# A change to a kernel

A Trainium2 kernel in Tile. Each change is traced through the code before it is run; then its result is given, and at the end why.

## The inputs

From the reference program:

~~~python
D_MODEL = 1024
BATCH = 1
SEQ = 1024
DEPTH = 2
D_MIX = D_MODEL
A_HEADS = 4
A_HEAD_DIM = 64
A_WIDTH = A_HEADS * A_HEAD_DIM
CHUNK = 128
B_HEADS = 8
B_HEAD_DIM = 64
B_WIDTH = B_HEADS * B_HEAD_DIM
DILATED_PAIRS = ((128, 1), (512, 4), (2048, 16))
ROT_DIM = B_HEAD_DIM // 4
ROPE_THETA = 500000.0
C_WIDTH = D_MIX - A_WIDTH - B_WIDTH
SSM_GROUP = 16
SSM_GROUPS = C_WIDTH // SSM_GROUP
SSM_STATE = 64
DT_MIN = 0.001
DT_MAX = 0.1
PROJ_WIDTH = 2 * A_WIDTH + 3 * B_WIDTH + C_WIDTH
N_EXPERTS = 16
N_EXPERT_GROUPS = 4
EXPERTS_PER_GROUP = N_EXPERTS // N_EXPERT_GROUPS
TOP_K = 2
D_EXPERT = D_MODEL // 2
MOE_BLOCK = 128
ALPHA = (2.0 * DEPTH) ** 0.25
BETA = (8.0 * DEPTH) ** -0.25
LN_EPS = 1e-5
NEG_INF = -1e30
kernel_name = 'hybrid_gmlp_dilated_s5_moe_deepnorm'
~~~

The reference program's inputs, by name, type and shape:

~~~text
x: float32 [1, 1024, 1024]
c: float32 [1, 1024]
positions: int32 [1, 1024]
ada_w: float32 [2, 1024, 6144]
ada_b: float32 [2, 6144]
w_in: float32 [2, 1024, 2304]
gm_ln_g: float32 [2, 256]
gm_ln_b: float32 [2, 256]
gm_ws: float32 [2, 4, 128, 128]
gm_bs: float32 [2, 4, 128]
ssm_lam_re: float32 [2, 16, 64]
ssm_lam_im: float32 [2, 16, 64]
ssm_log_dt: float32 [2, 16]
ssm_b_re: float32 [2, 16, 64, 16]
ssm_b_im: float32 [2, 16, 64, 16]
ssm_c_re: float32 [2, 16, 16, 64]
ssm_c_im: float32 [2, 16, 16, 64]
ssm_d: float32 [2, 16, 16]
glu_w: float32 [2, 256, 256]
glu_b: float32 [2, 256]
w_out: float32 [2, 1024, 1024]
ln1_g: float32 [2, 1024]
ln1_b: float32 [2, 1024]
router_w: float32 [1024, 16]
router_bias: float32 [16]
exp_w_gate: float32 [2, 16, 1024, 512]
exp_w_up: float32 [2, 16, 1024, 512]
exp_w_down: float32 [2, 16, 512, 1024]
ln2_g: float32 [2, 1024]
ln2_b: float32 [2, 1024]
~~~

## The kernel

This version passes the check below. Parts that the changes do not touch are left out, as marked.

~~~python
import math
from contextlib import ExitStack
from types import SimpleNamespace
import concourse.bass as bass
import concourse.tile as tile
from concourse import mybir
F32 = mybir.dt.float32
F32R = mybir.dt.float32r
I32 = mybir.dt.int32
AF = mybir.ActivationFunctionType
OP = mybir.AluOpType
AX = mybir.AxisListType
# ... lines 13 to 15 left out
T, D, DEPTH = 1024, 1024, 2
NT = T // 128
GRP, CH, ST = 16, 16, 64
NE, FE = 16, 512
# ... lines 20 to 59 left out
    def __init__(self, at=None):
        self.at = at
def _aps(xs):
    return [x for x in xs if isinstance(x, bass.AP)]
# ... lines 64 to 72 left out
        f, fl, kind = getattr(self._e, name), self._fl, self._kind
# ... lines 74 to 77 left out
class Flow:
    def __init__(self):
        self.now, self.seq, self.idle = 0.0, 0, 0.0
        self.tasks, self.live, self.back, self.key = [], {}, {}, {}
        self.busy = {"act": 0.0, "dve": 0.0, "pool": 0.0, "sp": 0.0, "dma": 0.0}
        self.ready, self.last, self.loose, self.filled = {}, {}, set(), {}
        self.most, self.has, self.of = {}, {}, {}
    def _start(self, kind, ins, outs):
        t = 0.0
        for x in ins + outs:
# ... lines 88 to 91 left out
        for x in outs:
            n = x.tensor.name
            if n not in self.loose and x.space != DRAM:
                t = max(t, self.last.get(n, 0.0))
        return t
    def _done(self, kind, ins, outs, end):
        for x in ins + outs:
            n = x.tensor.name
            self.last[n] = max(self.last.get(n, 0.0), end)
# ... lines 101 to 116 left out
    def note(self, kind, op, a, k):
# ... lines 118 to 123 left out
        ins = [x for x in aps if not any(x is o for o in outs)]
        scalars = any(isinstance(k.get(s), bass.AP) for s in ("bias", "scale")) or (
            op == "tensor_scalar" and len(ins) > 1) or "accum_out" in k
        t = max(self.busy[kind], self._start(kind, ins, outs))
        t += self.cost(kind, op, aps, scalars)
        self.busy[kind] = t
        self._done(kind, ins, outs, t)
        return t
    def dma(self, q, out, in_, ins=()):
        n = out.tensor.name
        outs = [] if self.last.get(n, 0.0) and self.last[n] == self.ready.get(n, (0.0, ""))[0] == self.filled.get(n) else [out]
        t = max(self.busy[q], self._start(q, [in_, *ins], outs))
        self.busy[q] = t = t + {"sp": 0.06, "act": 0.06, "pool": 1.05}[q]
        size = min(x.shape[0] * _free(x) for x in (out, in_))
        self.busy["dma"] = t = max(self.busy["dma"], t + 0.6) + size * 4 / 345e3
        self._done("dma", [in_, *ins], [out], t + 1.6)
        self.filled[n] = self.last[out.tensor.name]
        return t + 1.8
    def pe(self, us, out, ins, first=True):
        t = max(self.now, self._start("pe", ins, [out] if first else []))
        self.idle += t - self.now
        self.now = t = t + us
        self._done("pe", ins, [out], t)
    def on(self, *xs):
        return ("until", max(self.ready[x.tensor.name][0] + 0.2 for x in xs))
    def spawn(self, gen, prio=0):
        t = {"g": gen, "p": prio, "n": self.seq, "at": 0.0, "need": None, "send": None, "done": Event()}
        self.seq += 1
        self.tasks.append(t)
        self.tasks.sort(key=lambda t: (t["p"], t["n"]))
        return t["done"]
    def free(self, *tiles):
        for t in tiles:
            n = t.tensor.name
            k = self.key.pop(n)
            g = self.of.pop(n, None)
            if g:
                self.has[g] -= 1
            self.live[k] -= 1
            self.back.setdefault(k, []).append(self.last.get(n, 0.0))
    def _slots(self, t):
        out = []
        for pl in t["need"][1]:
# ... lines 167 to 170 left out
            out += [(x, i, pl) for i, x in enumerate(sorted(b))]
# ... lines 172 to 183 left out
    def _grant(self, t):
        _, _, shape, dt, m = t["need"]
        got = []
        for at, i, pl in self._slots(t)[:m or 1]:
# ... lines 188 to 199 left out
            self.last[n] = at
            got.append(tl)
        t["send"] = got if m else got[0]
    def run(self, until):
        while any(e.at is None for e in until):
# ... lines 205 to 213 left out
            else:
                assert soon is not None, ["no task can go on"] + [
# ... lines 216 to 221 left out
    def _step(self, t):
# ... lines 223 to 236 left out
        elif r[0] != "go":
            t["need"] = r
RAWS, UNITS, CHUNK = 2, 6, 1024
class Unit:
    def __init__(self, src, pools, n=512, after=None):
        self.src, self.pools, self.n, self.after = src, pools, n, after
# ... lines 243 to 249 left out
class Trunk:
    def __init__(self, ctx, tc, I, out):
        self.tc, self.nc, self.I, self.out = tc, tc.nc, I, out
        fl = self.fl = Flow()
        self.free = fl.free
# ... lines 255 to 257 left out
        self.wp = ctx.enter_context(tc.tile_pool(name="w", bufs=1))
        self.ps = ctx.enter_context(tc.tile_pool(name="ps", bufs=1, space=PSUM))
        self.dp = ctx.enter_context(tc.tile_pool(name="dram", bufs=1, space=DRAM))
# ... lines 261 to 267 left out
    def tile(self, pool, shape, dt, tag, bufs, m=None):
        return ("tile", [(pool, tag, bufs)], shape, dt, m)
    def dma(self, out, in_, q="sp"):
        {"sp": self.nc.sync, "act": self.nc.scalar, "pool": self.nc.gpsimd}[q].dma_start(out, in_)
        return self.fl.dma(q, out, in_)
# ... lines 273 to 285 left out
        return self.dma(dst, bass.AP(tensor=row.tensor, offset=row.offset,
                                     ap=[[0, dst.shape[0]], [1, dst.shape[-1]]]), q)
    def pace(self, us, kind="dve"):
        while self.fl.busy[kind] > self.fl.now + us:
            yield ("until", self.fl.busy[kind] - us)
    def calm(self):
        return self.pace(self.slack)
# ... lines 293 to 295 left out
    def rstd(self, tp, var, n=1, steps=False):
        v = self.v
        mk = lambda s, dt=F32: tp.tile([128, n], dt, name="rs_" + s, tag=f"rs_{s}{n}", bufs=self.small if n == 1 else 3)
# ... lines 299 to 321 left out
    def stats(self, tp, xs, width, junk=None, steps=False, act=False):
        n, nb = len(xs), max(1, width // 512)
        mv = tp.tile([128, n, 2], F32, name="bn_m", tag=f"bn_m{n}", bufs=self.small if n == 1 else 3)
        for j, x in enumerate(xs):
            if junk is not None and (j or n == 1 or act):
                s = tp.tile([128, 2], F32, name="bn_a", tag="bn_a", bufs=self.small)
                self.a.activation(junk, x, AF.Copy, accum_out=s[:, 0:1])
                self.a.activation(s[:, 1:2], s[:, 0:1], AF.Copy, scale=-1.0 / (32 * D))
                self.a.activation(mv[:, j, 0:1], s[:, 0:1], AF.Copy, scale=1.0 / D)
                self.a.activation(junk, x, AF.Square, bias=s[:, 1:2], scale=1.0 / 32, accum_out=mv[:, j, 1:2])
                if steps:
                    yield ("until", self.fl.ready[mv.tensor.name][0])
                continue
            st = tp.tile([128, nb, 6], F32, name="bn_s", tag="bn_s", bufs=self.small)
            for k in range(nb):
                self.v.bn_stats(st[:, k], x[:, k * (width // nb):(k + 1) * (width // nb)])
            self.v.bn_aggr(mv[:, j], st.rearrange("p a b -> p (a b)"))
            if steps:
                yield ("until", self.fl.busy["dve"])
        rs = yield from self.rstd(tp, mv[:, :, 1], n, steps)
        return [(mv[:, j, 0:1], rs[:, j:j + 1]) for j in range(n)]
    def affine(self, dst, x, st, scale, shift, tmp):
        self.v.scalar_tensor_tensor(tmp, x, st[0], scale, op0=OP.subtract, op1=OP.mult)
        self.v.scalar_tensor_tensor(dst, tmp, st[1], shift, op0=OP.mult, op1=OP.add)
    def affine_by(self, dst, x, st, scale, shift, tp):
        nm = tp.tile([128, 1], F32, name="nm", tag="nm", bufs=self.small)
# ... lines 348 to 365 left out
    def tr4(self, pb, xs, perm=None):
        for k, x in enumerate(xs):
# ... lines 368 to 371 left out
    def consts(self):
# ... lines 373 to 376 left out
        self.small = 4
# ... lines 378 to 389 left out
        self.rope = self.loose(cp.tile([128, 2, NT, 8], F32, name="rope"))
# ... lines 391 to 417 left out
        self.dma(R, bass.AP(tensor=self.dist.tensor, offset=self.dist.offset, ap=[[1, 128], [1, T]]), "act")
# ... lines 419 to 507 left out
    def param_loads(self, tp):
        I = self.I
        R = tp.tile([32, 2, 64], F32, name="R")
        for l in range(DEPTH):
            for w, n in enumerate(("ssm_lam_re", "ssm_lam_im")):
# ... lines 513 to 517 left out
        pos = tp.tile([128, NT], I32, name="pos")
        self.dma(pos, I["positions"].rearrange("o (t p) -> p (o t)", p=128), "act")
        return R, L0, pos
    def ssm_params(self, tp, R, L0, pos):
# ... lines 522 to 545 left out
        posf = tp.tile([128, NT], F32, name="posf")
# ... lines 547 to 603 left out
    def ssm_loads(self, l, tp):
        I = self.I
        tl = lambda s, sh: tp.tile(sh, F32, name="s_" + s, tag="s_" + s, bufs=1)
        B, Cn, Ds = tl("B", [128, 2, 8, 16]), tl("Cn", [128, 2, 2, 64]), tl("Ds", [16, 16, 16])
        for c, (bn, cn) in enumerate((("ssm_b_re", "ssm_c_re"), ("ssm_b_im", "ssm_c_im"))):
# ... lines 609 to 614 left out
    def ssm_setup(self, l, tp, B, Cn, Ds):
        v = self.v
        tl = lambda s, sh: tp.tile(sh, F32, name="s_" + s, tag="s_" + s, bufs=1)
# ... lines 618 to 634 left out
    def ssm_quarter(self, l, q, tp, Bb, C, Ds):
        v, S = self.g if l == 0 and q % 2 else self.v, self.ssm[l][q]
        tl = lambda s, sh: self.tile(tp, sh, F32, "s_" + s, 2 - l if s in ("W", "t9") else 1)
        g2 = slice(q * 2, q * 2 + 2)
        G = slice(l * 8 + q * 2, l * 8 + q * 2 + 2)
# ... lines 640 to 656 left out
        at = [self.dma(S[:, 3].rearrange("p (c k n) -> p c k n", c=2, k=2),
                       CA[:, :, :, 1:9].rearrange("p a b c d -> p a b (c d)"))]
# ... lines 659 to 689 left out
        sh = [128, 2, 8, 16]
        ub = [self.turn[1][:, c, :, G].rearrange("p k g -> p g k")[:, :, :, None].to_broadcast(sh) for c in range(2)]
        lb = [self.turn[0][:, c, :, G].rearrange("p k g -> p g k")[:, :, None, :].to_broadcast(sh) for c in range(2)]
        yield from self.cmul(two(Ev), ub, lb, t9[:, :, :8], v)
# ... lines 694 to 699 left out
    def ada_first(self):
        I, n = self.I, 1024
        wsrc = I["ada_w"][0].rearrange("(p k) n -> k p n", k=8)
        ws, at = [], {}
        for k in range(8):
            ws.append(self.loose((yield ("tile", self.slots, [128, 2, n], F32, None))))
# ... lines 706 to 718 left out
        def spread(h, c):
            t, ev = self.bc["sc" if h else "sh"]
# ... lines 721 to 734 left out
        for h, cs in parts:
            pb = yield self.bank("AY", len(cs))
            for k in range(8):
# ... lines 738 to 745 left out
                yield ("go",)
# ... lines 747 to 758 left out
    def ada(self, chunks, before, late=3.0, pe=True):
        yield ("wait", before)
        I, cp = self.I, self.cp
# ... lines 762 to 825 left out
    def row(self, tp, src, tag):
        t, ev = tp.tile([128, D], F32, name=tag, tag=tag, bufs=1), Event()
        def g():
            ev.at = self.bcast_load(t, src)
            yield ("go",)
# ... lines 831 to 834 left out
            yield ("wait", before[0])
        for u in units:
            if u.after:
                yield ("wait", u.after)
            if isinstance(u, Whole):
                u.tile = yield ("tile", u.pools, [128, 2 * CHUNK], F32, None)
                self.dma(u.tile.rearrange("p (k n) -> p k n", n=u.n), u.src())
                u.ready.at = self.fl.on(u.tile)[1]
                continue
            u.raw = yield ("tile", self.raws + u.more, [128, CHUNK], F32, None)
            if u.after:
                u.tile = yield ("tile", u.pools, [128, 2, CHUNK], F32R, None)
            self.dma(u.raw.rearrange("p (k n) -> p k n", n=u.n), u.src())
            u.loaded.at = self.fl.on(u.raw)[1]
    def splitter(self, units, before):
        if before:
            yield ("wait", before[1])
        for u in units:
            if isinstance(u, Whole):
                continue
            yield ("wait", u.loaded)
            if u.hold:
                yield ("wait", u.hold)
            if u.scale:
                g, last = u.scale
                yield ("wait", g.ready)
                r = u.raw.rearrange("p (k n) -> p k n", n=u.n)
                self.v.tensor_mul(r, r, g.tile[:, None, :].to_broadcast([128, CHUNK // u.n, u.n]))
                if last:
                    self.free(g.tile)
            if u.tile is None:
                u.tile = yield ("tile", u.pools, [128, 2, CHUNK], F32R, None)
            u.ready.at = self.split(u.tile[:, 0], u.tile[:, 1], u.raw)
            self.free(u.raw)
            yield ("go",)
    def weights(self, units):
        b = self.queue[-1] if self.queue else None
        self.queue.append((self.fl.spawn(self.loader(units, b), 0), self.fl.spawn(self.splitter(units, b), 1)))
    def transpose_in(self, i, h, last=None):
        t = self.hT[i] = yield ("tile", self.slots, [128, 2, 8, 128], F32R, None)
        for q in range(2):
            if last:
                yield from last(q)
            pb = yield self.bank()
            self.tr4(pb, [h[:, (q * 4 + k) * 128:(q * 4 + k + 1) * 128] for k in range(4)])
            o = slice(q * 4, q * 4 + 4)
            self.split(t[:, 0, o], t[:, 1, o], pb.rearrange("p (k n) -> p k n", k=4))
            self.free(pb)
            yield ("go",)
        self.hT_ready[i].at = self.fl.on(t)[1]
    def enter(self, l, tiles, tp, bc):
        n = len(tiles)
        xs = yield self.tile(tp, [128, D], F32, "x", 4, n)
        for i, x in zip(tiles, xs):
            self.dma(x, self.I["x"][0, i * 128:i * 128 + 128])
        yield self.fl.on(*xs)
        hs, junk = xs, tp.tile([128, D], F32, name="junk", tag="junk", bufs=1)
        st = yield from self.stats(tp, xs, D, junk if n > 1 else None)
        if n == 1:
            x, (mean, rs) = xs[0], st[0]
            yield ("wait", bc["sc"][1])
            self.v.scalar_tensor_tensor(x, x, mean, bc["sc"][0], op0=OP.subtract, op1=OP.mult)
            def shift(q):
                w = slice(q * 512, q * 512 + 512)
                yield ("wait", self.half[0][q])
                self.v.scalar_tensor_tensor(x[:, w], x[:, w], rs, bc["sh"][0][:, w], op0=OP.mult, op1=OP.add)
                if q == 1 and not tiles[0]:
                    self.shifted.at = self.fl.now
                yield self.fl.on(x)
            yield from self.transpose_in(tiles[0], x, shift)
            self.free(x)
            return
        for k in ("sc", "sh"):
            yield ("wait", bc[k][1])
        for k, x in enumerate(xs):
            if n > 1:
                yield from self.pace(1.0)
            self.affine(hs[k], x, st[k], bc["sc"][0], bc["sh"][0], hs[k])
            yield ("go",)
        for k, i in enumerate(tiles):
# ... lines 915 to 951 stand in the diff
        return [Unit(lambda u=u: src[u][:, :, c0:c0 + n], [(self.wp, "wu", UNITS)], n) for u in range(8 // kc)]
    def project(self, sets, last=False):
        for i in range(NT):
            yield ("wait", self.hT_ready[i])
            x = self.hT[i]
            for units, n, after in sets:
                kc = CHUNK // n
                pb = yield self.bank("A")
                for j, u in enumerate(units):
                    yield ("wait", u.ready)
                    for k in range(kc):
                        kk = j * kc + k
                        self.mm3(pb[:, :n], x[:, 0, kk], x[:, 1, kk], u.part(0, k), u.part(1, k), kk == 0, kk == 7)
                    if i == NT - 1:
                        self.free(u.tile)
                    if j % 2:
                        yield ("go",)
                after(i, pb)
            if last:
                self.free(x)
    def gmlp_setup(self, l, tp):
        I, v = self.I, self.v
        g = self.gm = {}
        mk = lambda s, sh: tp.tile(sh, F32, name="gm_" + s, tag="gm_" + s)
        wt, bs, lg, lb = (mk(*a) for a in (("wt", [128, 4, 128]), ("bs", [128, 4]), ("lg", [128, 256]), ("lb", [128, 256])))
        ws = yield self.tile(tp, [128, 512], F32, "uv", 2)
        w4 = ws.rearrange("p (h s) -> p h s", h=4)
        self.dma(w4, I["gm_ws"][l].rearrange("h t s -> t h s"))
        self.dma(bs, I["gm_bs"][l].rearrange("h t -> t h"))
        self.bcast_load(lg, I["gm_ln_g"][l])
        self.bcast_load(lb, I["gm_ln_b"][l])
        yield self.fl.on(ws)
        pb = yield self.bank()
        self.tr4(pb, [w4[:, h] for h in range(4)])
        v.tensor_mul(wt, pb.rearrange("p (a b) -> p a b", a=4), self.upper[:, None, :].to_broadcast([128, 4, 128]))
        self.free(pb, ws)
        g.update(wt=wt, bs=bs, lg=lg, lb=lb)
        self.pa_open.at = self.fl.now
    def gmlp(self, l, i, pb):
        yield ("wait", self.pa_open)
        v, g, tp = self.v, self.gm, self.pa
        uv = yield self.tile(tp, [128, 512], F32, "uv", 2)
        self.a.activation(uv, pb, AF.Gelu_apprx_tanh)
        self.free(pb)
        vv = uv[:, 256:512]
        t = yield self.tile(tp, [128, 256], F32, "gt", 2)
        yield self.fl.on(uv)
        st = yield from self.stats(tp, [vv], 256)
        self.affine(vv, vv, st[0], g["lg"], g["lb"], t)
        yield self.fl.on(uv)
        p2 = yield self.bank()
        for h in range(4):
            self.mm(p2[:, h * 64:h * 64 + 64], g["wt"][:, h], vv[:, h * 64:h * 64 + 64], True, True, 0.12)
        v.tensor_add(t.rearrange("p (h e) -> p h e", h=4), p2[:, 0:256].rearrange("p (h e) -> p h e", h=4),
                     g["bs"][:, :, None].to_broadcast([128, 4, 64]))
        v.tensor_mul(t, t, uv[:, 0:256])
        self.free(p2, uv)
        yield self.fl.on(t)
        p3 = yield self.bank()
        for k in range(2):
            self.tr(p3[:, k * 128:k * 128 + 128], t[:, k * 128:k * 128 + 128])
        at = yield self.tile(tp, [128, 2, 256], F32R, "at", 2)
        self.split(at[:, 0], at[:, 1], p3[:, 0:256])
        self.free(t, p3)
        yield self.fl.on(at)
        self.a_ready[i].at = self.mixed_out(l, 0, 2, i, at)
        self.free(at)
    def mixed_out(self, l, k, n, i, x, q="sp"):
        x = x.bitcast(F32).rearrange("p a (k t) -> p a k t", k=n)
        for a in range(2):
            t = self.dma(self.mixT[l][a, k * 128:(k + n) * 128, i * 128:i * 128 + 128].rearrange("(k p) t -> p k t", p=128),
                         x[:, a], q)
        return t
    def s_after(self, l, i, pb, tp):
        t = yield self.tile(tp, [128, 256], F32, "st", 2)
        self.a.activation(t, pb[:, 0:256], AF.Copy)
        self.free(pb)
        yield self.fl.on(t)
        self.s_ready[i].at = self.dma(self.sd[l][i * 128:i * 128 + 128], t)
        self.free(t)
# ... lines 1032 to 1059 left out
    def far_values(self, l):
        for c in range(2):
            t = self.vc[c] = self.loose((yield ("tile", self.slots, [128, 4, 512], F32, None)))
            n = 128 >> c
            self.vc_ready[c].at = self.dma(t[:n], self.vd[l][c * 512:c * 512 + 4 * n].rearrange("(m r) f -> m r f", r=4))
    def rotate(self, i, pb, scale, tp, dst=None):
# ... lines 1066 to 1097 left out
    def s5_quarter(self, l, q, U, Y, sp, ends):
        v = self.v
        fl = lambda a: a.rearrange("p a b -> p (a b)")
        mk = lambda n, sh: self.tile(sp, sh, F32, n, 2)
# ... lines 1102 to 1120 left out
        yield ("go",)
# ... lines 1122 to 1127 left out
        for c in range(2):
# ... lines 1129 to 1132 left out
            yield ("go",)
# ... lines 1134 to 1137 left out
        yield ("go",)
# ... lines 1139 to 1159 left out
    def s5(self, l, U, stack):
        I, v = self.I, self.v
        tp = self.pool(stack, "s5", "right")
# ... lines 1163 to 1174 left out
        for h in range(2):
            yT = U[:, h * 8:h * 8 + 8].rearrange("p g (j t) -> p (g j) t", t=8)
            yf.append(yT.rearrange("p j t -> p (j t)"))
            for q in range(2):
# ... lines 1179 to 1183 left out
                yield ("go",)
# ... lines 1185 to 1204 left out
        self.c_ready.at = t
    def attend(self, l, i, pr, kT, vt, P, O, tp, slot):
# ... lines 1207 to 1211 left out
        small = lambda s: tp.tile([128, 2], F32, name=s, tag=s, bufs=12)
        mx, sm = small("mx"), small("sm")
        pb = yield self.bank("AY", 2)
        hr = [slice(a * 64, a * 64 + 64) for a in range(2)]
        for a, r in enumerate(hr):
# ... lines 1217 to 1219 left out
        for a, r in enumerate(hr if far else ()):
# ... lines 1221 to 1236 left out
        at = [c * 128 for c in range((far + 3) // 4)]
        near = [fw + k * 128 for k in range(nb)]
        for a in range(2):
# ... lines 1240 to 1247 left out
            yield ("go",)
# ... lines 1249 to 1256 left out
        for k in range(nb):
            x = (len(at) + k) * 128
            for a, (hd, w) in enumerate(hw):
# ... lines 1260 to 1262 left out
        for c in range(len(at)):
            n = min(128, fw - c * 128)
            for a, (hd, w) in enumerate(hw):
# ... lines 1266 to 1270 left out
        yield ("go",)
# ... lines 1272 to 1275 left out
        if not self.b_left[i]:
            self.free(qt)
            oS = yield ("tile", self.slots, [128, 2, 512], F32R, None)
# ... lines 1279 to 1287 left out
    def attention(self, l, kT, vt, tp):
        ends = []
        for i in range(NT):
            yield ("wait", self.q_ready[i])
            O = yield self.tile(tp, [128, 4, 128], F32, "O", 2)
            for h in range(2):
                slot = yield ("tile", self.slots, [128, 4, 512], F32, None)
# ... lines 1295 to 1304 left out
    def route_consts(self, tp):
        nc, cp, v = self.nc, self.cp, self.v
        mk = lambda s, sh, dt=F32: cp.tile(sh, dt, name="rc_" + s)
        c = self.rc = {}
        it = tp.tile([128, 256], I32, name="rc_it")
        def iota(s, sh, pattern, base=0, mult=0):
            n = 1
            for d in sh[1:]:
                n *= d
            self.g.iota(it[:, :n] if len(sh) == 2 else it[:, :n].rearrange("p (a b) -> p a b", a=sh[1]),
                           pattern=pattern, base=base, channel_multiplier=mult)
            t = c[s] = mk(s, sh)
            v.tensor_copy(t if len(sh) == 2 else t.rearrange("p a b -> p (a b)"), it[:, :n])
        iota("i128", [128, 128], [[1, 128]])
        iota("tok", [128, NT], [[128, NT]], 1, 1)
# ... lines 1320 to 1328 left out
        for p, n in enumerate(CAPS):
# ... lines 1330 to 1336 left out
        for s in ("sc", "rank"):
            r[s] = mk(s, [128, NT, NE])
        r["e"] = mk("e", [128, NT, 2, NE], mybir.dt.bfloat16)
        r["cnt"] = mk("cnt", [128, NE])
        r["wts"] = mk("wts", [128, NT, 2])
# ... lines 1342 to 1344 left out
        r["hs"] = mk("hs", [128, 4, NE])
        r["ez"] = mk("ez", [128, NT])
        r["etw"] = mk("etw", [128, NT, 2])
# ... lines 1348 to 1357 left out
    def w_out(self, l):
# ... lines 1359 to 1361 left out
        for k, u in enumerate(units):
            u.scale = (gates[k // 4], k % 4 == 3)
        def load():
            for m, g in enumerate(gates):
# ... lines 1366 to 1371 left out
    def mix(self, l, i, units, last):
# ... lines 1373 to 1380 left out
        if last:
# ... lines 1382 to 1388 left out
        self.fl.spawn(self.mix_main(l, i, units, m, x, last), 5)
    def mix_x(self, l, i, x):
        self.dma(x, self.I["x"][0, i * 128:i * 128 + 128] if l == 0 else self.xres[i * 128:i * 128 + 128])
    def mix_main(self, l, i, units, m, x, last):
        pb = []
        m4 = m.rearrange("p a (k t) -> p a k t", k=8)
        for hf in range(2):
            b = yield self.bank("A")
            pb.append(b)
            for kh in range(4):
# ... lines 1399 to 1403 left out
                if last:
                    self.free(u.tile)
                if kh % 2:
                    yield ("go",)
        self.free(m)
        if last:
            self.mixed.at = self.fl.now
            self.fl.most["e"] = 8
        self.fl.spawn(self.mix_tail(l, i, pb, x, last), 2)
    def mix_tail(self, l, i, pb, x, last):
        v = self.v
        yield ("wait", self.mp_open)
        tp, bc = self.mp, self.mbc
# ... lines 1417 to 1424 left out
        yield ("wait", bc["lg"][1])
        yield ("wait", bc["lb"][1])
        yield self.fl.on(x)
        st = yield from self.stats(tp, [x], D, None, True)
        self.affine(x, x, st[0], bc["lg"][0], bc["lb"][0], x)
        yield self.fl.on(x)
        xa = yield self.tile(tp, [128, D], F32, "mxa", 2)
        if last:
            st = yield from self.stats(tp, [x], D, None, True)
            self.a.activation(xa, x, AF.Copy, scale=ALPHA)
        else:
            st = yield from self.stats(tp, [x], D, xa, True)
            self.a.activation(xa, x, AF.Copy, scale=ALPHA)
            yield self.fl.on(st[0][1])
        yield ("wait", bc["sc"][1])
        yield ("wait", bc["sh"][1])
        self.affine(x, x, st[0], bc["sc"][0], bc["sh"][0], x)
        yield self.fl.on(xa)
        self.dma(self.xa[l][i * 128:i * 128 + 128], xa)
        self.free(xa)
# ... lines 1445 to 1459 left out
        self.a.activation(self.rt["sc"][:, i], p[:, 0:NE], AF.Sigmoid)
# ... lines 1461 to 1472 left out
    def choose(self, j, tp):
        v, c, r = self.v, self.rc, self.rt
        mk = lambda s, *n: tp.tile([128, *n], F32, name="ch_" + s, tag="ch_" + s, bufs=1)
        sc, e12 = r["sc"][:, j:j + 4], r["e"][:, j:j + 4]
# ... lines 1477 to 1481 left out
        v.tensor_add(sel, sc, row(c["rb"]))
# ... lines 1483 to 1503 left out
        if j:
            v.tensor_add(n[:, 0], r["cnt"], r["hs"][:, 0])
# ... lines 1506 to 1513 left out
        v.tensor_mul(x, e12, sc[:, :, None, :].to_broadcast([128, 4, 2, NE]))
# ... lines 1515 to 1521 left out
        v.scalar_tensor_tensor(hr, rank, 256.0 if j else 128.0,
                               r["hs"][:, 2 if j else 3][:, None, :].to_broadcast([128, 4, NE]), op0=OP.is_ge, op1=OP.mult)
# ... lines 1524 to 1526 left out
    def choose_first(self, tp):
# ... lines 1528 to 1535 left out
        self.early_on.at = self.fl.on(r["eo"])[1]
        v.scalar_tensor_tensor(r["ec"], r["cnt"], 128.0 * EARLY, eh, op0=OP.min, op1=OP.mult)
        hs = r["hs"]
        v.tensor_scalar(x, pos, float(RANKED), None, op0=OP.is_equal)
        v.tensor_scalar(hs[:, 3], x, 128.0, None, op0=OP.mult)
        v.tensor_mul(hs[:, 2], r["cnt"], x)
        v.tensor_sub(hs[:, 0], hs[:, 3], hs[:, 2])
        v.tensor_scalar(hs[:, 2], hs[:, 2], -128.0, 0.0, op0=OP.add, op1=OP.max)
        v.tensor_scalar(x, x, -2.0 * T, None, op0=OP.mult)
        v.scalar_tensor_tensor(hs[:, 1], eh, -4.0 * T, x, op0=OP.mult, op1=OP.add)
    def first_slots(self, j, tp):
# ... lines 1547 to 1559 left out
        n, at = j + 4, j // 4 * EARLY
        z = mk("z", EARLY, NT)
# ... lines 1562 to 1586 left out
    def place(self, tp, xp):
        v, c, r = self.v, self.rc, self.rt
        mk = lambda s, sh, dt=F32: tp.tile(sh, dt, name="pl_" + s, tag="pl_" + s)
        tmp = lambda sh: tp.tile(sh, F32, name="pl_tmp", tag="pl_tmp%d" % (math.prod(sh) > 128 * 256), bufs=1)
# ... lines 1591 to 1593 left out
        pos, some = mk("pos", [128, 1, n]), mk("some", [128, n])
        v.tensor_add(some, cnt, r["hs"][:, 1])
# ... lines 1596 to 1608 left out
        v.scalar_tensor_tensor(ov, ov, 0.0, r["hs"][:, 2], op0=OP.max, op1=OP.add)
# ... lines 1610 to 1624 left out
        sl, s2 = mk("sl", [128, NT, NE]), mk("s2", [128, NT, NE])
        bc = lambda t: t[:, None, :].to_broadcast([128, NT, NE])
        v.tensor_tensor(sl, r["rank"], bc(r["ec"]), op=OP.is_ge)
        v.tensor_mul(sl, sl, bc(b0))
        v.tensor_add(sl, sl, r["rank"])
        v.tensor_tensor(s2, r["rank"], bc(ecap), op=OP.is_ge)
        v.tensor_mul(s2, s2, bc(d2))
        v.tensor_add(sl, sl, s2)
        sf, x = mk("sf", [128, 2 * NT]), tmp([128, NT, 2, NE])
        v.tensor_mul(x, sl[:, :, None, :].to_broadcast([128, NT, 2, NE]), r["e"])
# ... lines 1635 to 1646 left out
        self.ord_ready.at = self.fl.on(r["ord"])[1]
# ... lines 1648 to 1664 left out
        at = mk("at", [128, NBLK])
        v.tensor_copy(at, pb[:, :NBLK])
        self.to_row(r["idx"], at, tp, "pl_t")
        self.idx_ready.at = self.fl.on(r["idx"])[1]
# ... lines 1669 to 1671 left out
        self.wsl_ready.at = self.fl.on(r["wsl"])[1]
        self.free(pb)
        ic, b3, of = mk("ic", [128, NE]), tmp([128, NOVER, NE]), mk("of", [128, NOVER])
# ... lines 1675 to 1703 left out
    def early_units(self, l, places):
# ... lines 1705 to 1707 left out
        def load():
            yield ("wait", self.early_on)
            e = self.nc.sync.value_load(self.rt["eo"][0:1, 0:1], min_val=0, max_val=NE - 1)
            for j, u in enumerate(units):
# ... lines 1712 to 1725 left out
    def gather_first(self, l, h, evs, g_at, tp):
# ... lines 1727 to 1732 left out
        for b, ev in enumerate(evs):
# ... lines 1734 to 1737 left out
            ev.tile, ev.work, ev.last = x[:, b:b + 1], work[b], b == EARLY - 1
            yield from self.gathered(g, ev)
    def gathered(self, g, ev):
        gv = g.rearrange("p (f k) -> p k f", k=8)
        for q in range(2):
# ... lines 1743 to 1746 left out
            yield ("go",)
        self.free(g)
        ev.at = self.fl.on(ev.tile)[1]
# ... lines 1750 to 1754 left out
    def lanes_mm(self, o, x, us, xk, uk, start, stop):
        ps = [(0, 0)] if x.shape[1] == 1 else [(0, 0), (0, 1), (1, 0)]
        w = 128 // len(us)
        for i, (a, b) in enumerate(ps):
            for j, u in enumerate(us):
# ... lines 1760 to 1762 left out
    def expert(self, l, lanes, blocks, xes, ends, tp, early=False, keep=False, final=None):
# ... lines 1764 to 1766 left out
        for ln in lanes:
            for u in ln[2 * nu:]:
                u.uses = getattr(u, "uses", len(blocks))
        for w in range(2):
            pb = []
            for h in range(nu):
                us = [ln[w * nu + h] for ln in lanes]
                for j, b in enumerate(blocks):
# ... lines 1775 to 1780 left out
                    for k in range(kc):
                        self.lanes_mm(pb[j], xes[j].tile, us, h * kc + k, k, h + k == 0, h == nu - 1 and k == kc - 1)
                        if early:
                            yield ("go",)
                    if h == nu - 1:
# ... lines 1786 to 1795 left out
                        else:
# ... lines 1797 to 1802 left out
                            if not early or xes[j].last:
                                self.free(xes[j].tile)
                            ends.append(self.fl.spawn(self.down(l, lanes, b, hid[j], pb[j], tp, work, final), 4))
                    yield ("go",)
# ... lines 1807 to 1809 left out
    def down(self, l, lanes, b, hid, up, tp, work, final=None):
# ... lines 1811 to 1833 left out
        for h in range(nu):
            us = [ln[2 * nu + h] for ln in lanes]
            for u in us:
                yield ("wait", u.ready)
            for k in range(kc):
                for n in range(2):
                    kk = h * kc + k
                    self.lanes_mm(ys[n], hT, us, kk, k * 2 + n, kk == 0, kk == 3)
                    if nu == 2:
                        yield ("go",)
# ... lines 1844 to 1847 left out
            if h % 2:
                yield ("go",)
# ... lines 1850 to 1872 left out
        ix, xa = self.rt["eidx" if early else "idx"][:, b:b + 1], self.xa[l][:, :]
        if len(lanes) == 1:
            self.added.append(self.add_rows(xa, y, ix))
        else:
            self.add_rows(xa, y[0:64], ix[0:64])
            self.added.append(self.add_rows(xa, y, self.rt["idx2"][:, b - PAIRS:b - PAIRS + 1]))
# ... lines 1879 to 1883 left out
    def over(self, l):
        nc, v, tc, I, r = self.nc, self.nc.vector, self.tc, self.I, self.rt
        banks = yield self.bank("B", 2)
        n = nc.values_load(r["nov"][0:1, 0:1], min_val=0, max_val=NOVER)
        with ExitStack() as stk:
            tp = self.pool(stk, "over", "right")
            mk = lambda s, sh, dt=F32, b=1: tp.tile(sh, dt, name="ov_" + s, tag="ov_" + s, bufs=b)
            g2 = mk("g2", [128, D]) if l else self.g2[0]
            with tc.For_i(0, n, 1) as i:
# ... lines 1893 to 1903 left out
                def tr4(pb, xs):
                    for k, x in enumerate(xs):
# ... lines 1906 to 1912 left out
                for w, nm in enumerate(("exp_w_gate", "exp_w_up")):
# ... lines 1914 to 1941 left out
                if not l:
                    nc.gpsimd.indirect_dma_start(out=self.xa[l][:, :], in_=y, in_offset=None, compute_op=OP.add,
# ... lines 1944 to 1947 left out
    def over_end(self, l, y, mk, tp, ix):
        nc, v = self.nc, self.nc.vector
        at = bass.IndirectOffsetOnAxis(ap=ix, axis=0)
        x, xa = mk("x", [128, D]), self.xa[l][:, :]
        nc.gpsimd.indirect_dma_start(out=x, out_offset=None, in_=xa, in_offset=at)
        v.tensor_add(x, x, y)
        nc.gpsimd.indirect_dma_start(out=xa, in_=x, in_offset=None, out_offset=at)
        st, mv = mk("st", [128, 2, 6]), mk("mv", [128, 1, 2])
# ... lines 1956 to 1964 left out
        self.affine(y, x, (mv[:, 0, 0:1], rs[:, 0:1]), *self.lv_rows, y)
        nc.gpsimd.indirect_dma_start(out=self.out[0], in_=y, in_offset=None, out_offset=at, bounds_check=T - 1,
                                     oob_is_err=False)
    def leave_last(self, l, b, ys, wt, y, tp, written):
        v, x = self.v, self.last_x[b]
        first = b < NPLAN - 1
        lg, lb = self.lv_rows
        st = tp.tile([128, 2, 6], F32, name="lv_s", tag="lv_s", bufs=2)
        mv = tp.tile([128, 1, 2], F32, name="lv_m", tag="lv_m", bufs=2)
        for n in range(2):
# ... lines 1975 to 1978 left out
            if first:
                yield from self.pace(0.3)
# ... lines 1981 to 1983 left out
        if first:
            yield from self.pace(0.3)
        self.affine(x, x, (mv[:, 0, 0:1], rs[:, 0:1]), lg, lb, x)
# ... lines 1987 to 1991 left out
    def leave(self, l, tp, settled, written):
        self.fl.most["x"] = 6
        lg, lb = rows = yield self.tile(self.wp, [128, D], F32, "raw", RAWS, 2)
# ... lines 1995 to 1997 left out
        def two(i):
            yield ("wait", settled)
            x = yield ("tile", self.xslots, [128, 2, D], F32, None)
            for k in range(2):
                self.dma(x[:, k], self.xa[l][(i + k) * 128:(i + k + 1) * 128])
            yield self.fl.on(x)
            xs = [x[:, 0], x[:, 1]]
            junk = yield self.tile(tp, [128, D], F32, "g", 3)
            st = yield from self.stats(tp, xs, D, junk, True, True)
            self.free(junk)
            for k in range(2):
                yield from self.pace(0.3)
                self.affine(xs[k], xs[k], st[k], lg, lb, xs[k])
                yield ("until", self.fl.busy["dve"] + 0.2)
                self.dma(self.out[0, (i + k) * 128:(i + k + 1) * 128], xs[k])
            self.free(x)
        all_ = [self.fl.spawn(two(i), 4.5) for i in range(0, NT, 2)]
        for e in all_:
            yield ("wait", e)
        written.at = self.fl.now
    def leave_block(self, l, b, tp, settled):
        yield ("wait", settled)
        x = self.last_x[b] = yield ("tile", self.xslots, [128, D], F32, None)
        self.gather_rows(x, self.xa[l][:, :], self.rt["idx"][:, b:b + 1])
    def prep(self, st, tp, loads, sets):
        yield from self.masks(tp)
        yield from self.ssm_params(tp, *loads)
        st.close()
        with ExitStack() as st:
            yield from self.spread_masks(self.pool(st, "mk", "right"))
        with ExitStack() as st:
            rp = self.pool(st, "rc", "right")
            z = rp.tile([128, 512], F32, name="zero")
            self.g.memset(z, 0.0)
            yield self.fl.on(z)
            for l in range(DEPTH):
                for q in range(4):
                    self.dma(self.ssm[l][q][:, 2], z)
            self.route_consts(rp)
        yield from self.calm()
        with ExitStack() as st:
            yield from self.ssm_setup(0, self.pool(st, "setup", "right"), *sets)
        with ExitStack() as st:
            z = self.pool(st, "zero", "right").tile([128, D], F32, name="zero")
            self.g.memset(z, 0.0)
            yield self.fl.on(z)
            for t in (*self.xa, *self.h2):
                self.dma(t[T:T + 128], z)
        self.slack = 5.0
    def emit(self):
        fl, dp = self.fl, self.dp
        self.modrow = dp.tile([DEPTH, 6 * D], F32, name="modrow")
        two = lambda n, sh: [dp.tile(sh, F32, name=f"{n}{l}") for l in range(DEPTH)]
        self.sd, self.vd = two("sd", [T, 256]), two("vd", [768, 512])
        self.mixT = [dp.tile([2, D, T], F32, name=f"mixT{l}") for l in range(DEPTH)]
        self.xa, self.h2 = two("xa", [T + 128, D]), two("h2", [T + 128, D])
        self.xres = dp.tile([T, D], F32, name="xres")
        self.dist = dp.tile([128 * 9], F32, name="dist")
        self.ssm = [[dp.tile([128, 4, 512], F32, name=f"ssm{l}{q}") for q in range(4)] for l in range(DEPTH)]
        self.ssm_ready = [[Event() for q in range(4)] for l in range(DEPTH)]
        self.ada_ready = [[Event() for n in range(12)] for l in range(DEPTH)]
        self.wpools, self.raws = [(self.wp, "wu", UNITS)], [(self.wp, "raw", RAWS)]
        fl.most = {"w": 5, "x": 4, "m": 1, "e": 2}
        self.consts()
        self.front(0)
        self.w_first = self.first_units(0)
        self.hs = ExitStack()
        self.slots = [(self.pool(self.hs, "hT", "right"), "hT", NT)]
        self.wslots, self.xslots, self.mslots, self.eslots = ([(*self.slots[0], g)] for g in "wxme")
        b = self.begin(0)
        for l in range(DEPTH):
            b = self.layer(l, b)
    def first_units(self, l):
        return [self.w_in(l, 1536), self.w_in(l, 2048, 256), self.w_in(l, 0)]
    def front(self, l):
        I = self.I
        self.lv, self.ln_s = ExitStack(), ExitStack()
        self.vt_open = Event()
        if not l:
            self.open_vt(0)
        ln = self.ln = self.pool(self.ln_s, "ln", "right" if l else "left")
        self.bc = bc = {}
        if l:
            bc["lg"], bc["lb"] = self.row(ln, I["ln2_g"][l - 1], "lg"), self.row(ln, I["ln2_b"][l - 1], "lb")
            bc["sc"], bc["sh"] = self.mod(ln, l, 1, "sc"), self.mod(ln, l, 0, "sh")
        else:
            self.shifted = Event()
            self.half = [[Event(), Event()] for _ in range(2)]
            bc["sc"], bc["sh"] = ((ln.tile([128, D], F32, name=n), Event()) for n in ("sc", "sh"))
    def open_vt(self, at):
        self.vt = self.loose(self.pool(self.lv, "vt", "left").tile([128, NT, 512], F32, name="vt"))
        self.vt_open.at = at
    def begin(self, l):
        fl, I = self.fl, self.I
        ev = lambda n=NT: [Event() for _ in range(n)]
        self.a_ready, self.b_ready, self.q_ready, self.k_ready = ev(), ev(), ev(), ev()
        self.hT_ready, self.s_ready, self.mix_done, self.chosen = ev(), ev(), ev(), ev(2)
        self.c_ready, self.b_left, self.left, self.late_left = Event(), [4] * NT, [4, 4], 2 * NT
        self.pa_open, self.kq_open, self.at_open, self.s5_go = ev(4)
        self.vc, self.vc_ready = [None] * 2, ev(2)
        self.hT, self.q = [None] * NT, [None] * NT
        pa_s, kq_s = ExitStack(), ExitStack()
        b = SimpleNamespace(pa_s=pa_s, kq_s=kq_s, prep=None, sb=None)
        if l:
            self.front(l)
        ln, bc = self.ln, self.bc
        if l == 0:
            st, sb = ExitStack(), ExitStack()
            sets = self.ssm_loads(0, self.pool(sb, "ssm_in", "right"))
# ... lines 2107 to 2113 stand in the diff
        uk, uq = self.w_in(l, 1024), self.w_in(l, 512)
        if l == 0:
            fl.spawn(self.ada_first(), -1)
            for u in uq:
                u.hold = self.s5_go
            for u in uv:
                u.more, u.hold = self.wpools, self.shifted
            self.weights([u for us in self.w_first for u in us] + uk + uq)
            fl.spawn(self.ada([(0, n) for n in range(4, 12)], self.hT_ready[1]), 4)
            b.sb, b.prep = sb, fl.spawn(self.prep(st, tp, loads, sets), 4)
        else:
            fl.spawn(self.ada([(1, n) for n in range(6, 12)], self.hT_ready[3], 3.0, False), 4)
            for u in uk:
                u.hold = self.s5_go
            self.weights(uk + uq)
        tails, gm, qk, vs = [], [], [], []
        task = lambda to, f, *a: to.append(fl.spawn(f(*a), 3))
        def first():
            yield from self.project([(uv, 512, lambda i, pb: task(vs, self.v_after, l, i, pb)),
                                     (us, 256, lambda i, pb: task(tails, self.s_after, l, i, pb, ln))])
        def second():
            yield ("wait", m1)
            yield from self.project([(ua, 512, lambda i, pb: task(gm, self.gmlp, l, i, pb))])
        def keys():
            yield ("wait", m2)
            yield from self.project([(uk, 512, lambda i, pb: task(qk, self.k_after, i, pb))])
        def queries():
            yield ("wait", mk)
            yield from self.project([(uq, 512, lambda i, pb: task(qk, self.q_after, i, pb))], True)
        m1 = fl.spawn(first(), 6 if l else 5)
        m2 = fl.spawn(second(), 5)
        mk = fl.spawn(keys(), 5)
        mq = fl.spawn(queries(), 5)
        def left():
            yield ("wait", m2)
            for e in gm:
                yield ("wait", e)
            pa_s.close()
            self.pq = self.pool(kq_s, "pq", "left")
            self.kT = self.loose(self.pool(kq_s, "kT", "left").tile([128, 4, T], F32, name="kT"))
            self.kq_open.at = fl.now
        b.ins, b.m1, b.mq, b.left, b.tails, b.qk, b.vs = ins, m1, mq, left, tails, qk, vs
        return b
    def layer(self, l, b):
        fl, I = self.fl, self.I
        ev = lambda n=NT: [Event() for _ in range(n)]
        lu, lk, at_s = (ExitStack() for _ in range(3))
        pa_s, kq_s, prep, sb, ins, m1, mq, left, tails, qk, vs = (
            b.pa_s, b.kq_s, b.prep, b.sb, b.ins, b.m1, b.mq, b.left, b.tails, b.qk, b.vs)
        fl.run(ins + [m1])
        fl.run(tails)
        self.ln_s.close()
        pa = self.pa = self.pool(pa_s, "pa", "left")
        fl.spawn(self.gmlp_setup(l, pa), 1)
        fl.spawn(left(), 0)
        if l == 0:
            fl.run([prep])
            sb.close()
        U = self.loose(self.pool(lu, "U", "right").tile([128, 16, 128], F32, name="U"))
        with ExitStack() as st:
            fl.run([fl.spawn(self.s_turn(l, U, self.pool(st, "S0", "right")), 1)])
        fl.run([fl.spawn(self.s5(l, U, lk), 3)])
        lk.close()
        lu.close()
        self.att = self.pool(at_s, "att", "right")
        self.at_open.at = fl.now
        uo = self.w_out(l)
        self.mp_open, self.late, self.mixed = ev(3)
        if l == 0:
            fl.spawn(self.ada([(1, n) for n in range(6)], self.mixed, 3.0, False), 4)
        for u in uo[4:]:
            u.after = self.late
        self.weights(uo)
        def out():
            for i in range(NT):
                yield from self.mix(l, i, uo, i == NT - 1)
        fl.spawn(out(), 2)
        fl.run([self.kq_open, *vs])
        fl.spawn(self.far_values(l), 1)
        fl.run([fl.spawn(self.attention(l, self.kT, self.vt, self.att), 2), mq])
# ... lines 2194 to 2200 left out
        self.mp_open.at = fl.now
        bc = self.mbc = {k: (mp.tile([128, D], F32, name=k), Event()) for k in ("lg", "lb", "sc", "sh")}
        def rows():
            for k, r in (("lg", I["ln1_g"][l]), ("lb", I["ln1_b"][l])):
                bc[k][1].at = self.bcast_load(bc[k][0], r)
            for k, i in (("sc", 4), ("sh", 3)):
                for n in (2 * i, 2 * i + 1):
                    yield ("wait", self.ada_ready[l][n])
                bc[k][1].at = self.bcast_load(bc[k][0], self.modrow[l, i * D:(i + 1) * D])
# ... lines 2210 to 2243 left out
        with ExitStack() as st:
# ... lines 2245 to 2265 left out
            settled = self.settled = ev(3)
# ... lines 2267 to 2272 left out
            last = []
            def settle():
# ... lines 2275 to 2279 left out
                settled[1].at = max(self.added)
                if not l:
                    for k in range(2):
                        while len(last) <= k:
                            yield ("until", fl.now + 1.0)
                        yield ("wait", last[k])
                        settled[2 * k].at = max(self.added)
                        first_down.at = first_down.at or fl.now
            def halves():
                for k in range(2):
                    yield from self.expert(l, [ue[HALVES]], bh[k:k + 1], xh[k:k + 1], last, tp, keep=not k,
# ... lines 2291 to 2313 left out
            else:
                runs.append(fl.spawn(self.leave(l, tp, settled[1], written), 0))
                runs += [fl.spawn(self.leave_block(l, b, tp, settled[1]), 0) for b in bh]
            fl.run(runs)
            fl.run(ends + last)
# ... lines 2319 to 2324 left out
        self.hs.close()
# ... lines 2326 to 2335 left out
    arrays, I = {}, {}
# ... lines 2337 to 2339 left out
        I[name] = nc.dram_tensor(f"in_{name}_dram", a.shape, mybir.dt.from_np(a.dtype), kind="ExternalInput").ap()
# ... lines 2341 to 2347 left out
~~~

## The check

Each version is built for the chip and then run in the instruction-level simulator with its race detector on. The run must end, and the outputs must be finite and agree with the reference within bounds. A version can fail by a data race, a semaphore race, a deadlock, NaN or inf, wrong values, a read of memory that it has not written, or a refusal by the build. The simulator fills memory that was never written with NaN and refuses most reads of bytes that still belong to an earlier tile. Tile gives a tile its slot at its first write; tiles of one tag take their slots in the order in which the code first writes them, while other ready work may be reordered; a deadlock over slots is found when the kernel is built.

## Change 1, to the kernel above

~~~diff
--- before.py
+++ after.py
@@ -915,37 +915,29 @@
             yield self.fl.on(hs[k])
             yield from self.transpose_in(i, hs[k])
             self.free(hs[k])
-    def enter_on(self, l, tiles, tp, bc):
-        n = len(tiles)
-        last = tiles[0] >= NT // 2
-        yield ("wait", self.settled[2 if last else 0])
-        x = yield ("tile", self.slots, [128, 2, D], F32, None)
-        xs = [x[:, k] for k in range(n)]
-        for k, i in enumerate(tiles):
-            self.dma(xs[k], self.xa[l - 1][i * 128:i * 128 + 128])
-        hs = yield self.tile(tp, [128, D], F32, "t", 2, n)
+    def enter_on(self, l, i, tp, bc):
+        yield ("wait", self.settled[i * 2 // NT * 2])
+        x2 = yield ("tile", self.slots, [128, 2, D], F32, None)
+        x, junk = x2[:, 0], x2[:, 1] if i % 2 else None
+        self.dma(x, self.xa[l - 1][i * 128:i * 128 + 128])
         yield self.fl.on(x)
-        st = yield from self.stats(tp, xs, D, hs[-1] if n > 1 else None)
+        st = yield from self.stats(tp, [x], D, junk)
         for k in ("lg", "lb"):
             yield ("wait", bc[k][1])
-        for k in range(n):
-            yield from self.pace(0.6)
-            self.affine(xs[k], xs[k], st[k], bc["lg"][0], bc["lb"][0], xs[k])
+        yield from self.pace(0.6)
+        self.affine(x, x, st[0], bc["lg"][0], bc["lb"][0], x)
         yield self.fl.on(x)
-        for k, i in enumerate(tiles):
-            self.dma(self.xres[i * 128:i * 128 + 128], xs[k])
-        st = yield from self.stats(tp, xs, D, hs[-1] if n > 1 else None)
+        self.dma(self.xres[i * 128:i * 128 + 128], x)
+        st = yield from self.stats(tp, [x], D, junk)
         for k in ("sc", "sh"):
             yield ("wait", bc[k][1])
-        for k in range(n):
-            yield from self.pace(0.6)
-            self.affine(hs[k], xs[k], st[k], bc["sc"][0], bc["sh"][0], hs[k])
-            yield ("go",)
-        self.free(x)
-        for k, i in enumerate(tiles):
-            yield self.fl.on(hs[k])
-            yield from self.transpose_in(i, hs[k])
-            self.free(hs[k])
+        h = yield self.tile(tp, [128, D], F32, "t", 2)
+        yield from self.pace(0.6)
+        self.affine(h, x, st[0], bc["sc"][0], bc["sh"][0], h)
+        self.free(x2)
+        yield self.fl.on(h)
+        yield from self.transpose_in(i, h)
+        self.free(h)
     def w_in(self, l, c0, n=512):
         kc = CHUNK // n
         src = self.I["w_in"][l].rearrange("(h k p) n -> h p k n", k=kc, p=128)
@@ -2107,7 +2099,7 @@
             tp = self.pool(st, "prm", "right")
             loads = self.param_loads(tp)
         if l:
-            ins = [fl.spawn(self.enter_on(l, t, ln, bc), 4.4 + t[0] / 100) for t in ((0,), (1,), (2, 3), (4, 5), (6, 7))]
+            ins = [fl.spawn(self.enter_on(l, i, ln, bc), 4.4 + i / 100) for i in range(NT)]
         else:
             ins = [fl.spawn(self.enter(l, t, ln, bc), t[0]-2) for t in ((0,), (1,), (2, 3), (4, 5), (6, 7))]
         uv, us, ua = self.w_first
~~~

### Trace

1. Hunks in order.
 - `enter_on` now takes one tile index `i`. It takes one `self.slots` tile `x2` [128, 2, D] (tag "hT", NT = 8 slots). Half 0 is the row block `x`; half 1 is `junk` when `i` is odd.
 - Both `stats` calls are now n = 1, so the tags used are `bn_m1`, `rs_*1`, `bn_s` and `bn_a`. `bn_m2` and `rs_*2` fall out of use here.
 - `h` (tag "t", 2 bufs, pool `ln`) is requested after the second `stats` rather than before the first, and is no longer the junk buffer.
 - `self.free(x2)` comes before `transpose_in`.
 - `begin` spawns eight tasks at priority 4.40 to 4.47 instead of five.

2. Index of the settling event. `self.settled[i * 2 // NT * 2]` parses as ((2i)//8)*2. For i = 0 this is 0; i = 3 gives 6//8 = 0; i = 4 gives 8//8*2 = 2; i = 7 gives 14//8*2 = 2. The old rule was `tiles[0] >= NT // 2`, which gave 0 for tiles 0 to 3 and 2 for tiles 4 to 7. The mapping is the same, and `settled` has three entries, so index 2 exists.

3. Rows covered. Each task loads `self.xa[l - 1][i * 128:i * 128 + 128]` and writes the same rows of `xres`. Over i = 0..7 all 1024 rows are written once, as `mix_x` later reads them. `transpose_in(i, h)` sets `hT[i]` and `hT_ready[i]` for every i that `project` waits on. Nothing is missing.

4. Does any read touch bytes that nothing wrote? `x2[:, 0]` is filled by the DMA before `stats`. For even i, half 1 is never written and never read, because `junk` is None. The expression `x2[:, 0], x2[:, 1] if i % 2 else None` binds the conditional to the second element only, so `x` is always half 0. For odd i, `junk` is only an activation output. `h` is first written by `affine(h, x, ..., h)`: its first instruction writes `tmp` = h from x, and its second reads that h. Closed.

5. The `stats` branch. For even i, `junk is not None` is false, so two `bn_stats` over 512 columns and a `bn_aggr` run. For odd i, `n == 1` selects the ScalarE path:
 - the sum goes to `s[:, 0:1]`, and the bias is -sum/(32·1024) = -mean/32;
 - Square of (x/32 - mean/32), accumulated, is sum((x - mean)²)/1024, which is the variance;
 - `mv[:, 0, 0:1]` is the mean.

 Both branches return the same pair. The old code already used the ScalarE branch for j = 1, so among the odd tiles only tile 1 changes method. ScalarE computes in FP32 by the Trainium skill, so only rounding moves. The operands are SBUF fp32 [128, 1024] slices and [128, 1] scalars, legal for both engines.

6. Can `junk` writes disturb `x`? They lie in the same tile, at bytes 4096 to 8191 per partition against 0 to 4095. The Square reads half 0 and writes half 1. The `xres` DMA reads half 0, and nothing writes half 0 after the first `affine`, since the second writes `h`. The second `junk` pass overwrites junk on the same engine, and nobody reads it. The tile framework issues the semaphores for all these accesses. No race appears.

7. Slot release. `self.free(x2)` follows the emission of the last reader, the second `affine`. The `xres` DMA was emitted earlier too. The next tenant of that slot must wait for all of x2's accessors, the DMA included, through the tile release. Closed.

8. Can the eight "hT" slots jam? A task holds x2, then nothing, then `hT[i]`: at most one slot each, so eight tasks hold at most 8.
 - First half: tasks 0 to 3 hold at most 4 slots while the second block of layer 0's `ue[HALVES]` goes on. The old code ended that phase with `hT[0..3]` too, also 4. The transient differs: x was 3 slots (one for the pair) and now may be 4, but never beyond the old final count.
 - Suppose both `h` buffers are held by tasks waiting for an hT slot. Those two hold no slot, so the other six hold at most six. Two slots are left to expert tiles, which are freed as the experts run, or are already free. Layer 1's query project runs only after every hT is ready, and `far_values` and `attention` are later still. So progress exists.
 - How many slots that block needs at once stands in left-out lines. The bound of 4 held by the first half is unchanged, which is what can be checked.

9. Small tags: `bn_m1` has `self.small` buffers, set to 4 in the printed lines, and up to eight tasks may have live statistics. Does a fifth tile close a cycle? With steps False, the printed `stats` body yields nowhere of its own; `rstd` is partly left out but gets steps False too.
 - Say stats1 of tasks 0..4 are emitted before affine1 of task 0. Tile 5's write waits for affine1(0). That instruction needs x, mv(0), rs(0), lg and lb, all placed earlier, and writes x in place. It needs no new small tile.
 - For stats2, the release of mv(i) is affine2(i), which needs an `h` slot. That waits on the transposes and splits of an earlier `h` holder j. Task j is normally the lower index by priority, so stats2(j) has an earlier tag position. The chain runs toward earlier positions.
 - `bn_s` and `bn_a` are held only inside one `stats` call. A blocked `bn_aggr` keeps its `bn_s`, but affine1(0) does not need `bn_s`. No cycle.

10. Would a later task get `h` before an earlier one and turn that chain round? `h` is requested after waits on `bc["sc"]` and `bc["sh"]`, which are common to all tasks, and tasks are sorted by priority 4.4 + i/100. A reversal needs task j's stats2 four or more positions behind a stalled task i. No printed line stalls i alone at that point.

11. Space in `ln`: "t" remains 2 × 4 KiB, `bn_m2` and the n = 2 rstd tiles go, and no new tag appears. `x2` has the same shape as before. No growth.

12. `fl.on(x)` and `fl.dma` use `x.tensor.name`, which a slice shares with `x2`; `free(x2)` pops the same name. `hs`, `n` and `last` have no remaining uses in the function. `self.fl.run(ins + [m1])` takes the eight events as a list.

13. Weighing: indices, operands, initial writes and releases all close. The riskiest new access is the write of `bn_m1` with four buffers under eight tasks. It closes on `self.affine(x, x, st[0], ...)` being in place and needing no later tile. What remains is slot pressure during the overlap with the experts, partly in unseen lines. The forecast is a pass, with deadlock the likeliest alternative.

Verdict before the run: it passes the check (chance of passing: 80 in 100).

### Result

The version deadlocked.

~~~text
DeadlockException: Deadlock detected!
Tile bn_m_10061 (needed by I-10065, InstActivation from kernel.py::75) is waiting for a slot of tag 'bn_m1' of pool 'ln' (bufs=4); all of that tag's slots are held by bn_m_10027, bn_m_10043, bn_m_9928, bn_m_9944.
If the tiles on a line above must be live at the same time, raise bufs= for their tag or give some of them another tag.
  line 2334, in kernel: with tile.TileContext(nc) as tc, ExitStack() as ctx:
~~~

## Trying a fix

Step 9 saw eight tasks over four `bn_m1` buffers but wrongly closed the case. The message names `bn_m_10061`, wanted by `I-10065`: third after its tile, it fits the ScalarE branch's mean copy, after the `s` tile and two activations. Four earlier `bn_m` tiles hold `bufs=4`; the edge returning from their readers is not printed. `stats` takes `mv` by `tp.tile`, outside the flow's slot count, and its last reader is an `affine` emitted only after waits, `pace` and, for the second statistics, the grant of `h`. The old spawn line had two single tasks on `bn_m1` and three pairs on the three-buffer `bn_m2`, so every release was emitted before a slot was reused. The new `for i in range(NT)` lets a fifth live statistic come first. The repair must keep at most four tasks live. A gate in `enter_on` does so for `bn_m1` and `rs_*1` together and adds no bytes.

~~~diff
--- before.py
+++ after.py
@@ -918,4 +918,6 @@
     def enter_on(self, l, i, tp, bc):
         yield ("wait", self.settled[i * 2 // NT * 2])
+        if i >= self.small:
+            yield ("wait", self.hT_ready[i - self.small])
         x2 = yield ("tile", self.slots, [128, 2, D], F32, None)
         x, junk = x2[:, 0], x2[:, 1] if i % 2 else None
~~~

`hT_ready[i - 4]` is set only after both `affine` calls and the transposes of that task are emitted, so live tasks differ modulo four and four buffers suffice for `bn_m1` and the `rs_*1` results. Tasks 0 to 3 wait for none of tasks 4 to 7, so the gate closes no cycle, and it holds no slot while waiting. No space is added. What remains is a second fault in slot pressure on `hT`, or a different emission order meeting left-out lines. Chance of passing: 82 in 100.

The patched version passed the check.

The run confirms that limiting the overlapping tasks is enough; it does not show the edge that closed the cycle, and the patched version was not run on a chip. The gate also holds back the requests for `x2` and `h` and the `rs_*1` tiles, so the run alone does not single out `bn_m1`; the message does that. The patch cures the fault for the check, with more order than needed: the gate also delays the load of `x` and waits for transposes, giving up overlap between task i and task i - 4. "third after its tile" is wrong: 10065 is four past 10061, the third activation. "The repair must keep at most four tasks live" is too strong; more buffers could serve. In `leave`, four `two(i)` tasks share three `bn_m2` buffers, a count worth watching.

## Why change 1 failed

The message's rule decides, for the order emitted here: tiles of one tag that must be live together need that many `bufs`, or some of them another tag. Tile hands out the slots of one tag in the order of first writes, so a slot is safe to reuse when all accessors of its earlier tile, readers and writers, and all that they wait for, can run without the blocked write. Before the change the number of entry tasks on `bn_m1` (two, over four buffers) and on `bn_m2` (three, over three) stayed within the buffers, so no slot of these two tags was wanted before its last reader had been emitted.

On a chip. The build stops while the instructions are being ordered, so no program exists and nothing reaches a chip.

The trace in hindsight. Step 9 went wrong. It counted four buffers under eight tasks correctly, then closed with "No cycle". It said that the chain "runs toward earlier positions" and followed the second `affine` to `h` and to the transposes and splits of an earlier holder, but did not establish that those could run while a `bn_m1` write was blocked.

Step 11 is right that no space grows, but the `bn_m2` that it drops had also been a limit: its users moved into `bn_m1`, as step 1 shows. No step compared the old number of tasks on `bn_m1` and `bn_m2` with their buffers.

Step 10 looked only for a reversal of `h` order and rested on "No printed line stalls i alone at that point", which bounds no count of live tiles. Step 13 named the right access and closed it on the first `affine` alone. The patched version restores a bound on live tasks while keeping one task for each tile.

To carry over. When a change splits paired tasks or moves a throttling tile request later, count how many tasks can hold each directly allocated tile and compare with its `bufs`. If the count is larger, do not rely on reordering to free a slot unless every holder's last reader has been followed to its end.
